# A change to a kernel

A Trainium2 kernel in raw Bass. Each change is traced through the code before it is run; then its result is given, and at the end why.

## The inputs

From the reference program:

~~~python
D_MODEL = 1024
BATCH = 1
SEQ = 512
DEPTH = 2
DEC_BATCH = 8
DEC_SEQ = 8
PAST_LEN = 256
PAGE_SIZE = 128
N_A = DEPTH // 2
N_B = DEPTH - N_A
CONV_W = 31
N_HEADS = 16
N_KV = 4
GROUP = N_HEADS // N_KV
HEAD_DIM = D_MODEL // N_HEADS
KV_W = N_KV * HEAD_DIM
Q_W = N_HEADS * HEAD_DIM
L_CMP = 32
STRIDE = 16
CMP_R = L_CMP // STRIDE
CMP_HID = 2 * HEAD_DIM
L_SEL = 64
TOP_N = 16
WINDOW = 512
Q_BLK = 128
D_FF = (8 * D_MODEL + 3 * 256 - 1) // (3 * 256) * 256
N_MOD = 6 * DEPTH + 4
EPS = 1e-6
FORCE = 1e3
NEG = -1e30
kernel_name = 'yoco_conformer_nsa_decoder_step'
~~~

The reference program's inputs, by name, type and shape:

~~~text
x_prompt: float32 [1, 512, 1024]
x_sample: float32 [8, 8, 1024]
cache_kv: float32 [20, 128, 4, 4, 64]
page_table: int32 [8, 2]
state_win: float32 [8, 256, 2, 4, 64]
state_conv: float32 [1, 8, 30, 1024]
c_prompt: float32 [1, 1024]
c_sample: float32 [8, 1024]
w_ada: float32 [1024, 16384]
b_ada: float32 [16384]
norm_g: float32 [2, 2, 1024]
conv_w_pw1: float32 [1, 1024, 2048]
conv_b_pw1: float32 [1, 2048]
conv_w_dw: float32 [1, 31, 1024]
conv_b_dw: float32 [1, 1024]
conv_ln_g: float32 [1, 1024]
conv_ln_b: float32 [1, 1024]
conv_w_pw2: float32 [1, 1024, 1024]
ffn_w_up: float32 [2, 1024, 5632]
ffn_w_down: float32 [2, 2816, 1024]
kv_norm_g: float32 [1024]
w_kv: float32 [1024, 1536]
w_cmp1: float32 [2, 32, 64, 128]
w_cmp2: float32 [2, 128, 64]
pe_cmp: float32 [2, 32, 64]
nsa_w_in: float32 [1, 1024, 1072]
nsa_w_o: float32 [1, 1024, 1024]
final_norm_g: float32 [1024]
~~~

## The kernel

This version passes the check below. Parts that the changes do not touch are left out, as marked.

~~~python
from contextlib import ExitStack
import concourse.bass as bass
from concourse import mybir
F32 = mybir.dt.float32
F32R = mybir.dt.float32r
I32 = mybir.dt.int32
ACT = mybir.ActivationFunctionType
ALU = mybir.AluOpType
AX = mybir.AxisListType
P = 128
D = 1024
DC = D // P
TP = 512
NB, NT = 8, 8
TS = NB * NT
T = TP + TS
# ... lines 17 to 30 left out
NKS = PAST + TS
# ... lines 32 to 34 left out
NORMS = [(R_NG, 0, 1), (R_NG + 8, 3, 4), (R_KVG, 12, 13), (R_NG + 16, 6, 7), (R_NG + 24, 9, 10), (R_FING, 14, 15)]
# ... lines 36 to 45 left out
def _ffn_units(layer):
    out = []
    for hf in range(2):
        for p in range(FHC):
            out += [(f"up{layer}", 0, DC, hf * FH + p * P, P), (f"up{layer}", 0, DC, FF + hf * FH + p * P, P)]
        out += [(f"down{layer}", hf * FH, FHC, m * P, P) for m in range(DC)]
# ... lines 52 to 64 left out
STEPS = (CW + 3) // 4
# ... lines 66 to 69 left out
STRIP = 512
N_STRIP = 16 * D // STRIP
STRIPS_FIRST = 4
# ... lines 73 to 79 left out
assert STRIPS_FIRST + STRIPS_AHEAD + sum(STRIP_PLAN) + STRIPS_TAIL + STRIPS_LN + STRIPS_PW2 == N_STRIP
RING_ADA = 3
# ... lines 82 to 146 left out
def build(nc, a, o, c):
    ctx = ExitStack()
    with ctx:
        sems = {}
        def S(name):
            if name not in sems:
                sems[name] = ctx.enter_context(nc.semaphore(name))
            return sems[name]
        base = [(nc.sbuf_base + 31) // 32 * 32]
        def at(name, shape, off, dt=F32):
            return nc.alloc_sbuf_tensor_at(name, shape, dt, offset=off)
        def place(name, shape, dt=F32):
            n = 4
            for s in shape[1:]:
                n *= s
            off = base[0]
            base[0] += (n + 31) // 32 * 32
            return at(name, shape, off, dt)
# ... lines 165 to 168 left out
        x = place("x", [P, DC, T])
# ... lines 170 to 206 left out
        mods = place("mods", [P, 16 * DC, 1 + NB])
        rA = region(RING_ADA * 4 * STRIP * 4)
        ada = at("ada", [P, RING_ADA, 4, STRIP], rA)
# ... lines 210 to 221 left out
        nmin = at("nmin", [P, 2, 12], o3 + 896)
        sums = at("sums", [P, 2, 12], o3 + 1024)
        wgt = at("wgt", [P, 2, 12], o3 + 1152)
        assert o3 + 1312 <= rA + RING_ADA * 4 * STRIP * 4
        CPk = at("CPk", [P, 8, 4, NKV, P // 8], rF + 12 * T * 4)
        CPv = at("CPv", [P, 8, 4, NKV, P // 8], rF + 12 * T * 4 + 8192)
        expd = at("expd", [3 * NH, 3, P], rH + 34816)
        Pp = at("Pp", [P, 2, 8, TP], rH)
        Pc = at("Pc", [P, 2, G, NCP], rH + 32768)
        Pcs = at("Pcs", [P, 2, 16], rH + 33792)
        So = at("So", [P, HD], rH + 33920)
        rT = region(2 * T * 4)
        t2 = at("t2", [P, 2, T], rT)
        Cs = [at(f"Cs{i}", [P, 2, 512], off_) for i, off_ in enumerate((rW + 10240, rW + 18432, rR + 10752))]
        Cw = [at(f"Cw{i}", [P, 2, 512], off_) for i, off_ in enumerate((rW + 14336, rW + 22528, rT))]
        rR2 = region(T * 4)
        r = at("r", [P, T], rR2)
        oTs = at("oTs", [P, DC, TS], rR2)
# ... lines 240 to 248 stand in the diff
        stage = at("stage", [P, 2, D], rG)
        P2 = at("P2", [P, 8, 2 * NKV, TP // 16], rG)
        vc_s = at("vc_s", [NCS, NB, NKV, HD], rG)
        taps4 = at("taps4", [P, 2, 4, STEPS, 32], rG)
        ident = place("ident", [P, P])
        ones = place("ones", [P, P])
        vT = place("vT", [P, R_END])
        wdT = place("wdT", [P, CW * DC])
        rB = region(P * 4)
# ... lines 258 to 264 stand in the diff
        acoef = place("acoef", [P, DC, 1 + NB])
        epst = place("epst", [P, 1])
        scrap = place("scrap", [P, 1])
        distc = place("distc", [P, 4, NCP])
        maskc = place("maskc", [P, NCP])
        tmask = place("tmask", [P, NT])
        tabc = place("tabc", [P, NCS])
        rtmp = place("rtmp", [P, 2, TS])
        pgt = place("pgt", [1, NB * NPG], I32)
        qsc = place("qsc", [P, DC])
        slk = place("slk", [P, NH])
        nminS = place("nminS", [P, 2, 3])
        sumsS = place("sumsS", [P, 2, 3])
        wgtS = place("wgtS", [P, 2, 3])
        assert base[0] <= nc.sbuf_usable_end, (base[0], nc.sbuf_usable_end)
        ps = ctx.enter_context(nc.psum_tensor("ps", [P, 8, 512], F32))
        def tile(u, w=P):
            s = 2 * (u % RING)
            return ps[0:w, s:s + 2, 0:HT]
        def halves(ap):
            return ap.rearrange("p (b t) -> p b t", b=2)
        def half(t_, h):
            return t_[:, h * HT:(h + 1) * HT]
        def statsh(h):
            return ps[:, 6 + h, 0:HT]
# ... lines 290 to 296 stand in the diff
        raw_in = [S(f"raw_in{i}") for i in range(RING)]
        hi_ready, lo_ready = S("hi_ready"), S("lo_ready")
        tile_done, tile_free = S("tile_done"), S("tile_free")
        ada_in = [S(f"ada_in{i}") for i in range(3)]
        ada_used, ada_row, ada_tr, ada_ev = S("ada_used"), S("ada_row"), S("ada_tr"), S("ada_ev")
        x_upd = S("x_upd")
        W = {"pw1": a["conv_w_pw1"][0], "pw2": a["conv_w_pw2"][0], "kv": a["w_kv"],
             "in": a["nsa_w_in"][0], "wo": a["nsa_w_o"][0],
             "up0": a["ffn_w_up"][0], "up1": a["ffn_w_up"][1],
             "down0": a["ffn_w_down"][0], "down1": a["ffn_w_down"][1]}
        wada = a["w_ada"].rearrange("(c p) n -> p c n", p=P)
        def load_unit(sp, u, shift=0):
            name, r0, K, c0, w = UNITS[u]
            slot = u % RING
            src = W[name][r0:r0 + K * P, :].rearrange("(c p) n -> p c n", p=P)
            sp.dma_start(raw[:, slot, 0:K, 0:w], src[:, :, bass.ds(c0 + shift, w)]).then_inc(raw_in[slot], 16)
        def load_ada(sp, n):
            if n >= RING_ADA:
                sp.wait_ge(ada_used, n - RING_ADA + 1)
            c0, k0 = ORDER[n // 2] * STRIP, n % 2 * 4
            sp.dma_start(ada[:, n % RING_ADA], wada[:, k0:k0 + 4, c0:c0 + STRIP]).then_inc(ada_in[n % RING_ADA], 16)
        SPLIT_AHEAD = 3
        xi_rows = [P, P, P, P, TS, 120, 120]
# ... lines 320 to 324 left out
        page_rows = a["cache_kv"].rearrange("n (q e) t h d -> n q e (t h d)", e=2)
        win_rows = a["state_win"].rearrange("b (q e) t h d -> b q e (t h d)", e=2)
        kvp = o["kv_prompt"].rearrange("n s t h d -> n s (t h d)")
        kvs = o["kv_sample"].rearrange("b s t h d -> (b s) (t h d)")
        wps = o["win_prompt"].rearrange("b (n s) t h d -> (b n) s (t h d)", s=P)
        wss = o["win_sample"].rearrange("b s t h d -> b s (t h d)")
        CMP_PLAN = {0: [], 1: [], 2: [("bias", 0), ("turn", 0), ("turn", 1)], 3: [("turn", 2), ("turn", 3)],
                    4: [("hidden", 0)], 5: [("keys", 0)], 6: [("turn", 4), ("turn", 5)], 7: [("turn", 6), ("turn", 7)],
                    8: [("hidden", 1)], 9: [("keys", 1)], 10: [("pairs", 0)], 11: [("prompt", 0), ("prompt_out", 0)]}
        RT_PLAN = {0: [], 1: [0], 2: [1, 2], 3: [3, 4], 4: [5, 6], 5: [7, 8], 6: [9, 10, 11], 7: [12, 13, 14]}
        def turned(eng, m):
            j = TURN[m]
            eng.wait_ge(S("pt_act") if j % 2 else S("pt_dve"), j // 2 + 1)
        def smp_done(eng):
            for par in range(2):
                mine = [b for b in range(NB) if TURN[("s_oturn", b, 0)] % 2 == par]
                if mine:
                    turned(eng, ("s_oturn", mine[-1], 0))
        block = ctx.enter_context(nc.Block())
# ... lines 344 to 350 stand in the diff
                while n_ada < min(n, 2 * N_STRIP):
                    load_ada(sp, n_ada)
                    n_ada += 1
            u_next = 0
            def unit():
                nonlocal u_next
                if u_next >= RING:
                    sp.wait_ge(lo_ready, u_next - RING + 1)
                load_unit(sp, u_next)
                u_next += 1
            strips(4)
            unit()
            unit()
            strips(8)
            unit()
            strips(9)
            unit()
            strips(11)
# ... lines 369 to 371 left out
            strips(2 * (STRIPS_FIRST + STRIPS_AHEAD) + RING_ADA)
# ... lines 373 to 378 left out
            def plain(to):
                nonlocal u_next
                while u_next < to:
                    sp.wait_ge(lo_ready, u_next - RING + 1)
                    load_unit(sp, u_next)
                    u_next += 1
            for layer in range(2):
                if layer:
                    plain(U_WO)
                    for b in range(NB):
                        if b < 2:
                            sp.wait_ge(tile_done, U_WO)
                        elif b == 2:
                            sp.wait_ge(S("gs_dve"), 2)
                            sp.wait_ge(S("pt_pe"), TURN[("p_gates", 0, 0)] + 1)
                        else:
                            sp.wait_ge(S("s_pv"), b - 2)
                        for pg in range(NPG):
                            page = sp.value_load(pgt[0:1, b * NPG + pg:b * NPG + pg + 1], min_val=0,
                                                 max_val=a["cache_kv"].shape[0] - 1)
                            n = PG // 2
                            sp.dma_start(Cs[b % 3][pg * n:(pg + 1) * n],
                                         page_rows[bass.ds(page, 1), :, :, 512:1024].rearrange("n q e f -> (n q) e f"))\
                                .then_inc(S(f"s_in{b % 3}"), 16)
                        sp.dma_start(Cw[b % 3][:], win_rows[b]).then_inc(S(f"s_in{b % 3}"), 16)
                    sp.wait_ge(S("s_pv"), NB)
                    plain(U_WO + RING)
                for hf in range(2):
                    u0 = U_FFN[layer] + hf * F_UNITS
                    plain(u0)
                    n = 2 * LOOP_PAIRS
                    with sp.Fori(0, LOOPS) as i:
                        for k in range(n):
                            sp.wait_ge(lo_ready, i * n + (u0 + k - RING + 1))
                            load_unit(sp, u0 + k, shift=i * (LOOP_PAIRS * P))
# ... lines 414 to 417 left out
        def _(pool):
# ... lines 419 to 434 left out
            nc.gpsimd.memset(cpad[:], 0.0).then_inc(S("const"), 1)
# ... lines 436 to 440 left out
            pool.wait_ge(ada_used, 2 * STRIPS_FIRST - 1)
# ... lines 442 to 446 left out
            for j in range(DC):
                if j >= 2:
                    pool.wait_ge(S("cs_pe"), j - 1)
                nc.gpsimd.tensor_tensor(taps4[:, j % 2], sel32[:].unsqueeze(1).unsqueeze(1).to_broadcast([P, 4, STEPS, 32]),
# ... lines 451 to 456 left out
            pool.wait_ge(ada_ev, 16 * DC)
# ... lines 458 to 498 left out
            for tb in range(5):
# ... lines 500 to 504 left out
                else:
                    pool.dma_start(kvs, stage[0:TS, 0, :]).then_inc(S("kv_out0"), 16)
# ... lines 507 to 528 left out
            for tb in range(5):
                n = P if tb < 4 else TS
# ... lines 531 to 535 left out
            pool.wait_ge(S("y_out0"), 48)
            pool.wait_ge(S("y_out1"), 32)
            pool.wait_ge(S("thru"), 16 * (1 + NB))
        @block.scalar
        def _(act):
            A = nc.scalar.activation
            def split_hi(u, ub=None):
                if u >= NU:
                    return
                K, w = UNITS[u][2], UNITS[u][4]
                if ub is None:
                    act.wait_ge(raw_in[u % RING], 16 * (u // RING + 1))
                    if u >= RING:
                        act.wait_ge(tile_done, u - RING + 1)
                else:
                    i, n = ub
                    act.wait_ge(raw_in[u % RING], i * (16 * n // RING) + 16 * (u // RING + 1))
                    act.wait_ge(tile_done, i * n + (u - RING + 1))
                A(wh[:, u % RING, 0:K, 0:w], raw[:, u % RING, 0:K, 0:w], ACT.Copy).then_inc(hi_ready, 1)
# ... lines 555 to 568 stand in the diff
                A(halves(r[:]), stats0, ACT.Sqrt, scale=1.0 / D, bias=epst[:]).then_inc(S("st_rms"), 1)
            def square(g, m):
                act.wait_ge(x_upd, DC * HALF_RES[g] + m + 1)
                if m >= 2:
                    act.wait_ge(S("st_add"), 5 * g + max(m - 2, 1))
                A(t2[:, m % 2, :], x[:, m, :], ACT.Square).then_inc(S("st_sq"), 1)
            def square_half(g, m, h):
                if h == 0:
                    act.wait_ge(S("x_half"), 2 * g + m - DC + 3)
                    act.wait_ge(S("st_add"), 5 * g + m - 2)
                else:
                    act.wait_ge(x_upd, DC * HALF_RES[g] + m + 1)
                A(half(t2[:, m % 2], h), half(x[:, m], h), ACT.Square).then_inc(S("st_sqh"), 1)
            def root_half(g, h):
                act.wait_ge(S("st_ck"), 2 * g + h + 1)
                A(half(r, h), statsh(h), ACT.Sqrt, scale=1.0 / D, bias=epst[:]).then_inc(S("st_rms"), 1)
            def hi_half(g, h, cc):
                k = HALF_NORM[g]
                n = HT if h == 0 else TP - HT
                act.wait_ge(S("n_t"), 2 * DC * g + DC * h + cc + 1)
                dst = Hh if k < 5 else xf
                A(dst[:, cc, h * HT:h * HT + n], t2[:, cc % 2, h * HT:h * HT + n], ACT.Identity,
                  bias=mods[:, NORMS[k][1] * DC + cc, 0:1]).then_inc(S("n_hi"), 1)
            def end_stage(g):
# ... lines 593 to 610 left out
                if g == 3:
                    for tb in range(2):
                        act.wait_ge(S("f_pe"), tb + 1)
                        A(stage[:, tb].rearrange("p (b f) -> p b f", b=2), ps[:, 2 * tb:2 * tb + 2, :], ACT.Copy).then_inc(S("fe_act"), 1)
                else:
                    act.wait_ge(S("n_s"), 3 * g + 3)
                    A(Hh[:, :, TP:T], fs[:], ACT.Copy).then_inc(S("n_hi"), 1)
                for cc in range(DC):
                    hi_half(g, 1, cc)
            def norm3_hi():
                act.wait_ge(tile_done, U_IN)
                act.wait_ge(S("n3_s"), 3)
                A(Hh[:, :, TP:T], fs[:], ACT.Copy).then_inc(S("n3_hi"), 1)
                for cc in range(DC):
                    act.wait_ge(S("n3_t"), cc + 1)
                    A(Hh[:, cc, 0:TP], t2[:, cc % 2, 0:TP], ACT.Identity,
                      bias=mods[:, NORMS[3][1] * DC + cc, 0:1]).then_inc(S("n3_hi"), 1)
# ... lines 628 to 643 left out
            A(cpad[:, :, 0:1 + NB], ps[:, 6, 0:72].rearrange("p (b k) -> p k b", k=DC), ACT.Copy).then_inc(S("vec_act"), 1)
            def block_out(bk, at_=1):
# ... lines 646 to 653 left out
                A(dst, src, ACT.Copy).then_inc(S("xi_act"), 1)
# ... lines 655 to 659 left out
            act.wait_ge(S("xi_dve"), 5)
            act.wait_ge(S("xi_act"), 5)
# ... lines 662 to 673 left out
            def norm0_smp(q):
                act.wait_ge(S("n0_s"), 3 * q + 3)
                A(Hh[:, 4 * q:4 * q + 4, TP:T], fs[:, 4 * q:4 * q + 4], ACT.Copy).then_inc(S("n0_hi"), 1)
            def norm0_hi(cc):
                act.wait_ge(S("n0_t"), cc + 1)
                A(Hh[:, cc, 0:TP], t2[:, cc % 2, 0:TP], ACT.Identity, bias=mods[:, cc, 0:1]).then_inc(S("n0_hi"), 1)
# ... lines 680 to 685 left out
            norm0_hi(3)
            split_hi(2)
            norm0_smp(1)
            for cc in range(4, DC):
                norm0_hi(cc)
            for h in range(2):
                block_out(5, h)
            def sample_rows(j):
                if j == 0:
                    act.wait_ge(S("wd4"), 2)
                    act.wait_ge(S("xi_act"), 9)
                act.wait_ge(tile_free, 2 * (j + 1))
                if j:
                    act.wait_ge(S("cs_pe"), j)
                for g in range(4):
                    for sh in range(4):
                        n = (CW - 1 + NT - sh) * NB
                        A(us4[32 * sh:32 * sh + 32, g, 0:n], u_s[32 * g:32 * g + 32, j, sh:, :].rearrange("p t b -> p (t b)"),
# ... lines 704 to 710 stand in the diff
                for k in range(2):
                    u = 2 * j + k
                    if STRIP_PLAN[u] > 1:
                        strip_out(s_, s_ - 1)
                        s_ += 1
                    if k == 1:
                        act.wait_ge(tile_done, u + 1)
                        if j >= 2:
                            act.wait_ge(tile_free, 2 * (j - 1))
                        else:
                            act.wait_ge(S("n0_lo"), 10)
                        A(halves(t2[:, j % 2, :]), tile(u), ACT.Sigmoid,
                          bias=vT[:, R_B1 + DC + j:R_B1 + DC + j + 1]).then_inc(S("sig"), 1)
                    if u == 1:
                        split_hi(3)
                        strip_out(s_, None)
                        for h in range(2):
                            block_out(6, h)
# ... lines 729 to 745 left out
            A(stage[0:CW - 1, 0, :].rearrange("p (b f) -> p b f", b=2), ps[0:CW - 1, 0:2, :], ACT.Copy).then_inc(S("cr_ev"), 1)
            A(stage[0:TS, 1, :].rearrange("p (b f) -> p b f", b=2), ps[0:TS, 2:4, :], ACT.Copy).then_inc(S("cr_ev"), 1)
            act.wait_ge(S("ln_pe"), DC)
            A(halves(mu[:]), stats0, ACT.Copy, scale=1.0 / D).then_inc(S("ln_mu"), 1)
# ... lines 750 to 753 left out
            A(halves(r[:]), stats0, ACT.Sqrt, scale=1.0 / D, bias=epst[:]).then_inc(S("ln_rms"), 1)
            strip_out(s_, s_ - 1)
            s_ += 1
            for cc in range(DC):
                act.wait_ge(S("ln_t"), cc + 1)
                A(y[:, cc, :], t2[:, cc % 2, :], ACT.Silu, scale=vT[:, R_LNG + cc:R_LNG + cc + 1],
                  bias=vT[:, R_LNB + cc:R_LNB + cc + 1]).then_inc(S("ln_s"), 1)
                act.wait_ge(S("ln_s"), cc + 1)
                A(Hh[:, cc, :], y[:, cc, :], ACT.Copy).then_inc(S("ln_hi"), 1)
# ... lines 763 to 770 left out
            def ffn(layer):
                act.wait_ge(S("n_lo"), 17 * (1 if layer == 0 else 3))
                for hf in range(2):
                    u0 = U_FFN[layer] + hf * F_UNITS
                    q0 = (2 * layer + hf) * FHC
                    for p in range(FHC):
# ... lines 777 to 785 left out
                        A(ah[:, p, :], t, ACT.Copy).then_inc(S("ff_hi"), 1)
                    for m in range(DC - 2 if hf else DC):
                        split_hi(u0 + 2 * FHC + m + SPLIT_AHEAD)
                        if hf:
# ... lines 790 to 793 left out
            def cmp_turn(b):
# ... lines 795 to 797 left out
                A(CPv[:, :, b % 4].rearrange("p f h n -> p h n f"),
                  ps[:, 7, :].rearrange("p (h n f) -> p h n f", h=NKV, f=8), ACT.Copy).then_inc(S("cp_act"), 1)
            def cmp_hidden(g2):
                n = 4 * NKV * NCS
                for t in range(2):
# ... lines 803 to 806 left out
                    A(dst, ps[:, 6 + t, 0:n], ACT.Silu, bias=peb[:, t:t + 1]).then_inc(S("hc"), 1)
            def cmp_bias():
                act.wait_ge(S("hp_pe"), 1)
                A(peb[:], ps[:, 6, 0:2], ACT.Copy).then_inc(S("hc"), 1)
                act.wait_ge(S("hc"), 1)
            def cmp_prompt():
                for t in range(2):
                    act.wait_ge(S("hp_pe"), 2 + t)
                    A(t2[:, 0, P * t:P * t + G * NCP], ps[:, 6 + t, 0:G * NCP], ACT.Silu, bias=peb[:, t:t + 1]).then_inc(S("hc"), 1)
            for f in range(12):
# ... lines 817 to 819 left out
                for what, arg in CMP_PLAN[f]:
                    if what == "bias":
# ... lines 822 to 828 left out
            def rows_out(k):
                tb, g3 = k // 3, k % 3
                n = P if tb < 4 else TS
# ... lines 832 to 838 left out
                A(dst, src, ACT.Copy).then_inc(S("rt_ev"), 1)
                if g3:
                    A(vrow[0:n, tb, g3 - 1].rearrange("p h d -> p (h d)"), src[:, 256:512], ACT.Copy).then_inc(S("rt_ev"), 1)
            norm3_hi()
            act.wait_ge(S("slopes"), 2 * NH)
            for t in range(DC):
# ... lines 845 to 848 left out
                A(halves(qT[:, t, :]), tile(u), ACT.Identity, scale=qsc[:, t:t + 1]).then_inc(S("q_act"), 1)
# ... lines 850 to 854 left out
            def exps(n, a):
                i = KVI(n)[1]
                L, k = P * (i + 1), SLOT[("score", n, a)]
                for par in range(2):
                    s = 2 * (2 * (a // 2) + par) + a % 2
                    act.wait_ge(S("sc"), 2 * k + par + 1)
                    A(Pp[:, n % 2, s, 0:L], Pp[:, n % 2, s, 0:L], ACT.Exp, scale=-1.0, bias=nmin[:, n % 2, s:s + 1],
                      accum_out=sums[:, n % 2, s:s + 1]).then_inc(S("pexp"), 1)
            def evacuate(m):
# ... lines 864 to 867 left out
                if what == "turn":
# ... lines 869 to 871 left out
                    A(PT[0:K, 1, :], src[0:K], ACT.Copy).then_inc(S("pt_act"), 1)
                elif what == "p_gates":
                    A(gates[:].rearrange("p i h r -> p i (h r)"),
                      src[:, 0:4 * 48].rearrange("p (i f) -> p i f", i=4), ACT.Copy).then_inc(S("pt_act"), 1)
                elif what == "vc":
                    A(vc_s[:, 2 * n:2 * n + 2].rearrange("p b h d -> p (b h d)"), src[0:NCS], ACT.Copy).then_inc(S("pt_act"), 1)
                elif what == "s_keys":
                    if n:
                        act.wait_ge(S("sc_pe"), SLOT[("s_score", n - 1, 0)] + 1)
                    A(KT[:, x_], src.rearrange("p (a e q) -> p a e q", a=2, e=2), ACT.Copy).then_inc(S("pt_act"), 1)
                elif what == "s_turn":
                    if n:
                        act.wait_ge(S("s_pv"), n)
                    A(PTs[:, 3 * x_:3 * x_ + 2].rearrange("p a q -> p (a q)"), src[:, 0:256], ACT.Copy).then_inc(S("s_pta"), 1)
                    if x_ == 0:
                        A(PTs[0:NCS, 6], src[0:NCS, 384:512], ACT.Copy).then_inc(S("s_pta"), 1)
                    A(PTs[0:TS, 3 * x_ + 2], src[0:TS, 256:384], ACT.Copy).then_inc(S("pt_act"), 1)
                elif what == "s_oturn":
                    q = src[0:HD, 0:P].rearrange("p (c r t) -> p c r t", c=DC, r=2)
                    A(oTs[0:HD, :, NT * n:NT * n + NT], q[:, :, 0], ACT.Copy).then_inc(S("o_smp"), 1)
                    A(oTs[HD:P, :, NT * n:NT * n + NT], q[:, :, 1], ACT.Copy).then_inc(S("pt_act"), 1)
            for at_, m in enumerate(ATT):
# ... lines 894 to 899 left out
                elif what == "s_score":
                    k = SLOT[m]
                    act.wait_ge(S("s_z"), 5 * n + 1)
                    A(Ps[:, n % 2, 0, :], Ps[:, n % 2, 0, :], ACT.Exp, scale=-1.0, bias=nminS[:, n % 2, 1:2],
                      accum_out=sumsS[:, n % 2, 1:2]).then_inc(S("s_exp"), 1)
                    act.wait_ge(S("sc"), 2 * k + 2)
                    A(Ps[:, n % 2, 1, :], Ps[:, n % 2, 1, :], ACT.Exp, scale=-1.0, bias=nminS[:, n % 2, 2:3],
                      accum_out=sumsS[:, n % 2, 2:3]).then_inc(S("s_exp"), 1)
                    act.wait_ge(S("s_z"), 5 * n + 3)
                    A(Pcs[:, n % 2, 0:NCS], Pcs[:, n % 2, 0:NCS], ACT.Exp, scale=-1.0, bias=nminS[:, n % 2, 0:1],
                      accum_out=sumsS[:, n % 2, 0:1]).then_inc(S("s_exp"), 1)
                elif what == "out" and ITEMS[n][0] == "prompt":
# ... lines 912 to 914 left out
                    A(Oh[:, 2 * kv:2 * kv + 2, P * i:P * i + P],
                      ps[:, 6 + n % 2, 0:2 * P].rearrange("p (g q) -> p g q", g=2), ACT.Copy).then_inc(S("o_hi"), 1)
                elif m in TURN and TURN[m] % 2:
                    evacuate(m)
                if at_ == SPLIT_WO:
                    smp_done(act)
                    A(Oh[:, :, TP:T], oTs[:], ACT.Copy).then_inc(S("os_hi"), 1)
# ... lines 922 to 929 left out
            for tb in range(2, 5):
                n = P if tb < 4 else TS
                act.wait_ge(S("f_pe"), tb + 1)
                act.wait_ge(S(f"y_out{tb % 2}"), 16 * (tb // 2))
                A(stage[0:n, tb % 2, 512:1024], ps[0:n, 2 * (tb % 3) + 1, :], ACT.Copy).then_inc(S("fe_act"), 1)
        @block.vector
        def _(dve):
# ... lines 937 to 946 left out
            def coefficients(k, n):
                g0, sh, sc = NORMS[k]
                dve.wait_ge(ada_ev, 2 * max(4 * (sh + 1), 4 * (sc + 1)))
                V.scalar_tensor_tensor(acoef[:], mods[:, sc * DC:(sc + 1) * DC, :], 1.0,
# ... lines 951 to 967 left out
            def residual_lo(g, m):
                gt = GATES[HALF_RES[g]] * DC + m
                dve.wait_ge(S("tile_half"), 2 * g + m - DC + 3)
                V.scalar_tensor_tensor(x[:, m, 0:HT], tile(end_unit(g) + m - DC + 2)[:, 0, :], mods[:, gt, 0:1],
                                       x[:, m, 0:HT], ALU.mult, ALU.add).then_inc(S("x_half"), 1)
            def residual_hi(g, m):
# ... lines 974 to 977 left out
                V.tensor_tensor(rtmp[:, m % 2, :].rearrange("p (b t) -> p b t", b=NB),
                                t[:, 1, HT - TS:HT].rearrange("p (b t) -> p b t", b=NB),
                                mods[:, gt, 1:].unsqueeze(2).to_broadcast([P, NB, NT]), ALU.mult).then_inc(S("r_s"), 1)
                V.scalar_tensor_tensor(x[:, m, HT:TP], t[:, 1, 0:TP - HT], mods[:, gt, 0:1], x[:, m, HT:TP],
# ... lines 982 to 984 left out
            def end_stage(g):
# ... lines 986 to 996 left out
                def low(h, cc):
                    n = HT if h == 0 else TP - HT
                    if k < 5:
                        dve.wait_ge(S("n_hi"), 17 * g + 9 * h + cc + 1)
                        V.scalar_tensor_tensor(Hl[:, cc, h * HT:h * HT + n], t2[:, cc % 2, h * HT:h * HT + n],
                                               mods[:, sh * DC + cc, 0:1], Hh[:, cc, h * HT:h * HT + n].bitcast(F32),
# ... lines 1003 to 1035 left out
                V.tensor_tensor(f3, f3, r[:, TP:T].unsqueeze(1).to_broadcast([P, DC, TS]), ALU.mult).then_inc(S("n_s"), 1)
                dve.wait_ge(S("n_s"), 3 * g + 2)
                V.tensor_tensor(f4, f4, per_seq(mods[:, sh * DC:(sh + 1) * DC, 1:]), ALU.add).then_inc(S("n_s"), 1)
# ... lines 1039 to 1047 left out
            def norm3():
# ... lines 1049 to 1054 left out
                V.tensor_tensor(fs[:], fs[:], r[:, TP:T].unsqueeze(1).to_broadcast([P, DC, TS]), ALU.mult).then_inc(S("n3_s"), 1)
                dve.wait_ge(S("n3_s"), 2)
                V.tensor_tensor(f4, f4, per_seq(mods[:, sh * DC:(sh + 1) * DC, 1:]), ALU.add).then_inc(S("n3_s"), 1)
# ... lines 1058 to 1066 left out
                for cc in range(DC):
                    dve.wait_ge(S("n3_hi"), cc + 2)
                    V.scalar_tensor_tensor(Hl[:, cc, 0:TP], t2[:, cc % 2, 0:TP], mods[:, sh * DC + cc, 0:1],
# ... lines 1070 to 1072 left out
            def residual(rs, m, u):
# ... lines 1074 to 1077 left out
                V.tensor_tensor(rtmp[:, m % 2, :].rearrange("p (b t) -> p b t", b=NB),
                                t[:, 1, HT - TS:HT].rearrange("p (b t) -> p b t", b=NB),
                                mods[:, g, 1:].unsqueeze(2).to_broadcast([P, NB, NT]), ALU.mult).then_inc(S("r_s"), 1)
                V.scalar_tensor_tensor(x[:, m, 0:HT], t[:, 0, :], mods[:, g, 0:1], x[:, m, 0:HT],
                                       ALU.mult, ALU.add).then_inc(S("r_p"), 1)
                V.scalar_tensor_tensor(x[:, m, HT:TP], t[:, 1, 0:TP - HT], mods[:, g, 0:1], x[:, m, HT:TP],
# ... lines 1084 to 1086 left out
            for bk in range(5):
                dve.wait_ge(S("xi_pe"), bk + 1)
                n = xi_rows[bk]
                V.tensor_copy(x[:, 0:4, bk * P:bk * P + n],
                              ps[:, 2 * ROW_BANK[bk], 0:4 * n].rearrange("p (c t) -> p c t", c=4)).then_inc(S("xi_dve"), 1)
            def add_squares(c0, c1):
                V.tensor_tensor(sqb[:, c0, :], sqb[:, c0, :], sqb[:, c1, :], ALU.add).then_inc(S("st_a0"), 1)
            for cc in (0, 4):
# ... lines 1095 to 1100 left out
                if cc == 0:
# ... lines 1102 to 1104 left out
                    V.tensor_copy(badaT[:], ps[:, 7, 384:512]).then_inc(S("vec_dve"), 1)
# ... lines 1106 to 1109 left out
            dve.wait_ge(S("xi_act"), 5)
            dve.wait_ge(S("xi_dve"), 5)
            dve.wait_ge(S("vec_dve"), 3)
            dve.wait_ge(S("st_r"), 1)
            def norm0(q):
                c4 = slice(4 * q, 4 * q + 4)
                dve.wait_ge(ada_ev, 8 * (q + 1))
                V.scalar_tensor_tensor(acoef[:, c4, :], mods[:, DC + 4 * q:DC + 4 * q + 4, :], 1.0,
# ... lines 1118 to 1126 left out
                V.tensor_tensor(fs[:, c4, :], fs[:, c4, :], r[:, TP:T].unsqueeze(1).to_broadcast([P, 4, TS]), ALU.mult).then_inc(S("n0_s"), 1)
                dve.wait_ge(S("n0_s"), 3 * q + 2)
                V.tensor_tensor(f4, f4, per_seq(mods[:, c4, 1:]), ALU.add).then_inc(S("n0_s"), 1)
# ... lines 1130 to 1134 left out
                def low(cc):
                    dve.wait_ge(S("n0_hi"), cc + q + 2)
                    V.scalar_tensor_tensor(Hl[:, cc, 0:TP], t2[:, cc % 2, 0:TP], mods[:, cc, 0:1],
# ... lines 1138 to 1220 left out
            dve.wait_ge(ada_ev, 8 * 3)
# ... lines 1222 to 1225 left out
            def ffn(layer):
                for hf in range(2):
                    u0 = U_FFN[layer] + hf * F_UNITS
                    q0 = (2 * layer + hf) * FHC
# ... lines 1230 to 1239 left out
                    dve.wait_ge(x_upd, DC * (1 + 3 * layer + hf))
                    for m in range(DC - 2 if hf else DC):
                        u = u0 + 2 * FHC + m
                        residual(1 + 3 * layer + hf, m, u)
                        split_lo(u + SPLIT_AHEAD)
                        if hf:
                            add_square(1 + 2 * layer, m)
            dve.wait_ge(ada_ev, 4 * N_STRIP)
# ... lines 1248 to 1382 left out
            def evacuate(m):
# ... lines 1384 to 1392 left out
                elif what == "s_gates":
                    tm = t2[:, 1, 0:3 * TS].rearrange("p (f t) -> p f t", t=NT)
                    V.tensor_tensor(tm, src[:, 0:3 * TS].rearrange("p (f t) -> p f t", t=NT),
# ... lines 1396 to 1404 left out
                elif what == "s_turn":
# ... lines 1406 to 1410 left out
                    V.tensor_copy(PTs[0:TS, 3 * x_ + 2], src[0:TS, 256:384]).then_inc(S("pt_dve"), 1)
# ... lines 1412 to 1458 left out
            for tb in range(2, 5):
                n = P if tb < 4 else TS
# ... lines 1461 to 1464 left out
        def _(pe):
            M = nc.tensor.matmul
            def tr(out, in_):
                return nc.tensor.transpose(out, in_, ident[0:in_.shape[0], 0:in_.shape[0]])
            def dense(u, hi, lo, ready=None, tiles=1, midway=None, ahead=None):
                K, w = UNITS[u][2], UNITS[u][4]
                pe.wait_ge(lo_ready, u + tiles)
                if u + tiles > RING:
                    pe.wait_ge(tile_free, u + tiles - RING)
                for k in range(K):
                    if ahead:
                        ahead(k)
                    if ready:
                        ready(k)
                    if midway and k == K // 2:
                        midway()
                    for v in range(u, u + tiles):
                        s = v % RING
                        for i, (wt, rt) in enumerate(((wh, hi), (wh, lo), (wl, hi))):
                            for h in range(2):
                                last = M(ps[0:w, 2 * s + h, 0:HT], wt[:, s, k, 0:w], rt[:, k, h * HT:(h + 1) * HT],
                                         start=(k == 0 and i == 0), stop=(k == K - 1 and i == 2))
                        if k == K - 1:
                            last.then_inc(tile_done, 1)
# ... lines 1489 to 1499 stand in the diff
                strip_half(s_, 1)
            convs = 0
            def turn_strip(s_):
                pe.wait_ge(ada_row, s_ + 1)
                if convs:
# ... lines 1505 to 1513 stand in the diff
                last.then_inc(done, 1)
            def stat_half(g, h):
                pe.wait_ge(S("st_addh"), 2 * g + h + 1)
                M(statsh(h), ones[:], half(mu, h), start=True, stop=False)
                pe.wait_ge(S("st_sqh"), 4 * g + 2 * h + 2)
                M(statsh(h), ones[:], half(t2[:, (DC - 1) % 2], h), start=False, stop=True).then_inc(S("st_ck"), 1)
            def block_of(u, k, h, hi, lo, K):
                s = u % RING
                for i, (wt, rt) in enumerate(((wh, hi), (wh, lo), (wl, hi))):
                    last = M(ps[:, 2 * s + h, 0:HT], wt[:, s, k, :], rt[:, k, h * HT:(h + 1) * HT],
                             start=(k == 0 and i == 0), stop=(k == K - 1 and i == 2))
                return last
            def last_pair(g, hi, lo):
                u0 = end_unit(g)
                K = UNITS[u0][2]
                for h in range(2):
                    for u in (u0, u0 + 1):
                        if h == 0:
# ... lines 1532 to 1538 left out
            def first_three(g):
                u0 = end_unit(g) + 2
                pe.wait_ge(lo_ready, u0 + 2)
                pe.wait_ge(tile_free, u0 + 2 - RING)
                for k in range(DC):
                    if k == 3:
                        stat_half(g, 1)
                    pe.wait_ge(S("n_lo"), 17 * g + k + 1)
                    for u in (u0, u0 + 1):
                        block_of(u, k, 0, Hh, Hl, DC)
                pe.wait_ge(lo_ready, u0 + 3)
                pe.wait_ge(tile_free, u0 + 3 - RING)
                for k in range(DC):
                    block_of(u0 + 2, k, 0, Hh, Hl, DC)
                for k in range(DC):
                    pe.wait_ge(S("n_lo"), 17 * g + 9 + k + 1)
                    for u in (u0, u0 + 1):
                        last = block_of(u, k, 1, Hh, Hl, DC)
                        if k == DC - 1:
                            last.then_inc(tile_done, 1)
                for k in range(DC):
                    last = block_of(u0 + 2, k, 1, Hh, Hl, DC)
# ... lines 1561 to 1567 stand in the diff
                n = xi_rows[bk]
                pe.wait_ge(S(f"xi_in{ROW_BUF[bk]}"), 16)
                if ROW_BANK[bk] in ROW_BANK[:bk]:
                    before = max(k for k in range(bk) if ROW_BANK[k] == ROW_BANK[bk])
                    if before < 5:
                        pe.wait_ge(S("xi_dve"), before + 1)
                    pe.wait_ge(S("xi_act"), before + 1 if before < 5 else 2 * before - 3)
                for cc in range(DC):
                    last = tr(ps[:, 2 * ROW_BANK[bk] + cc // 4, (cc % 4) * n:(cc % 4 + 1) * n],
                              rows_in(bk)[:, cc * P:(cc + 1) * P])
                last.then_inc(S("xi_pe"), 1)
            for bk in range(2):
                block_in(bk)
            pe.wait_ge(S("const"), 4)
            pe.wait_ge(S("vec_act"), 1)
            strip_half(0, 0)
            for bk in range(2, 5):
                block_in(bk)
            strip_half(0, 1)
            pe.wait_ge(S("vec_in"), 16 * 8)
            pe.wait_ge(S("wd_in"), 16 * 3)
            tr(ps[:, 7, 0:R_END], rows0[0:R_END, 0, :])
            tr(ps[:, 7, R_END:R_END + 124], rows0[0:124, 1, :])
            tr(ps[:, 7, R_END + 124:R_END + 248], rows0[0:124, 2, :])
            tr(ps[:, 7, 384:512], rows0[:, 3, :]).then_inc(S("vec_pe"), 1)
            strip_half(1, 0)
            strip_half(1, 1)
            pe.wait_ge(S("xi_dve"), 3)
            pe.wait_ge(S("xi_act"), 3)
# ... lines 1597 to 1609 left out
            pe.wait_ge(S("xi_dve"), 5)
            pe.wait_ge(S("xi_act"), 5)
            def normed0(cc):
                pe.wait_ge(S("n0_lo"), cc + 2 + cc // 4)
            def first_strips(k):
                if k == 1:
                    turn_strip(3)
                elif k == 4:
                    block_in(5)
                elif k == 6:
                    strip_half(4, 0)
            s_ = STRIPS_FIRST + STRIPS_AHEAD
            def next_strip():
                nonlocal s_
                strip(s_)
                turn_strip(s_ - 1)
                s_ += 1
            def sample_conv(j):
                pe.wait_ge(S("taps_in"), j + 1)
# ... lines 1629 to 1635 stand in the diff
            strip_half(4, 1)
            block_in(6)
            pe.wait_ge(S("xi_act"), 9)
            for u in range(2, U_PW2):
                dense(u, Hh, Hl, midway=next_strip if STRIP_PLAN[u] > 1 else None)
                if u in CONV_AT:
                    pe.wait_ge(ada_ev, 4 * (s_ - 1))
                    sample_conv(CONV_AT[u])
                    convs += 1
                if STRIP_PLAN[u]:
                    next_strip()
            pe.wait_ge(ada_ev, 4 * (s_ - 1))
            sample_conv(DC - 2)
            convs += 1
            next_strip()
            pe.wait_ge(tile_free, U_PW2)
            for cc in range(DC):
                tr(ps[0:CW - 1, cc // 4, (cc % 4) * P:(cc % 4 + 1) * P], u_p[:, cc, TP:TP + CW - 1])
            for cc in range(DC):
                last = tr(ps[0:TS, 2 + cc // 4, (cc % 4) * P:(cc % 4 + 1) * P],
# ... lines 1656 to 1662 left out
            pe.wait_ge(ada_ev, 4 * (s_ - 1))
# ... lines 1664 to 1691 left out
            def ffn(layer):
                for hf in range(2):
                    u0 = U_FFN[layer] + hf * F_UNITS
                    q0 = (2 * layer + hf) * FHC
                    if hf == 0:
                        first_three(2 * layer)
                    for p in range(RING * (hf == 0), 2 * FHC):
# ... lines 1699 to 1701 left out
                    updated(u0 + 2 * FHC, ah, al, 1 + 2 * layer if hf else None, ready, 1)
            ffn(0)
            w1s = (w1k, w1v)
            def cmp_bias():
                pe.wait_ge(S("w1_in"), 32)
                pe.wait_ge(S("st_rms"), 5)
                for t in range(2):
                    for j in range(LC // 2):
                        last = M(ps[:, 6, t:t + 1], w1s[t][:, j, :], vT[:, R_PE + 16 * t + j:R_PE + 16 * t + j + 1],
# ... lines 1711 to 1713 left out
            def cmp_turn(b):
# ... lines 1715 to 1721 left out
                for t in range(2):
                    for h in range(NKV):
                        last = tr(ps[:, 6 + t, h * P:(h + 1) * P], Cb[b % 2][:, NKV * t + h].rearrange("p e d -> p (e d)"))
                last.then_inc(S("ct_pe"), 1)
            def cmp_hidden(g2):
# ... lines 1727 to 1729 left out
                for t, cp in enumerate((CPk, CPv)):
                    for j in range(LC // 2):
                        last = M(ps[:, 6 + t, 0:n], w1s[t][:, j, :],
# ... lines 1733 to 1735 left out
            def cmp_keys(g2):
                n = 4 * NKV * NCS
                pe.wait_ge(S("hc"), 2 + 2 * g2)
                M(ps[0:HD, 6, 0:n], w2t[:, 0, :], t2[:, 1, 0:n], start=True, stop=True).then_inc(S("kc_pe"), 1)
            def cmp_prompt():
# ... lines 1741 to 1743 left out
                for t in range(2):
                    for j in range(LC // 2):
                        last = M(ps[:, 6 + t, 0:G * NCP], w1s[t][:, j, :],
# ... lines 1747 to 1749 left out
            def cmp_prompt_out():
                pe.wait_ge(S("hc"), 7)
                M(ps[0:HD, 6, 0:G * NCP], w2t[:, 0, :], t2[:, 0, 0:G * NCP], start=True, stop=True).then_inc(S("kc_pe"), 1)
                for h in range(NKV):
                    last = M(ps[0:NCP, 7, h * HD:(h + 1) * HD], t2[:, 0, P + h * NCP:P + (h + 1) * NCP], w2t[:, 1, :],
# ... lines 1755 to 1758 left out
            for f in range(12):
                if f >= RING:
                    dense(U_KV + f, Hh, Hl)
                for what, arg in CMP_PLAN[f]:
                    if what == "bias":
# ... lines 1764 to 1774 left out
            def rows(k):
                tb, g3 = k // 3, k % 3
                n = P if tb < 4 else TS
                if k >= 2:
                    pe.wait_ge(S("rt_ev"), 5 * ((k - 2) // 3) + (1, 3, 5)[(k - 2) % 3])
                for ff in range(4):
                    last = tr(ps[0:n, 6 + k % 2, ff * P:(ff + 1) * P], kvT[:, KV_SLOT[4 * g3 + ff], tb * P:tb * P + n])
# ... lines 1782 to 1789 left out
            def scores(n, a):
# ... lines 1791 to 1795 left out
                for par in range(2):
                    rows_ = slice(64 * par, 64 * par + 64)
                    keys = kvT if kv % 2 == par else Ksw
                    last = M(ps[:, 2 * (k % 2) + par, 0:L], qT[rows_, 2 * kv + a // 2, P * i:P * i + P],
                             keys[rows_, 2 * br + kv // 2, 0:L], start=True, stop=True)
                last.then_inc(S("sc_pe"), 1)
            def cmp_scores(n):
# ... lines 1803 to 1806 left out
                for g in range(G):
                    rows_ = slice(64 * (g % 2), 64 * (g % 2) + 64)
                    last = M(ps[:, 2 * (k % 2) + g % 2, g // 2 * NCP:(g // 2 + 1) * NCP], qT[rows_, 2 * kv + g // 2, P * i:P * i + P],
# ... lines 1810 to 1816 left out
            def turn(m):
# ... lines 1818 to 1825 left out
                for g in range(G):
                    src = Pp[:, n % 2, 2 * g + br, kb * P:(kb + 1) * P] if br < 2 else Pc[:, n % 2, g, :]
                    last = tr(ps[0:K, bank, g * P:(g + 1) * P], src)
                last.then_inc(S("pt_pe"), 1)
            def product(n, x_):
# ... lines 1831 to 1839 left out
                for par in range(2):
                    last = M(ps[64 * par:64 * par + 64, 6 + it % 2, 0:2 * P], v,
# ... lines 1842 to 1844 left out
            def s_keys(m):
# ... lines 1846 to 1849 left out
                for kp in range(2):
                    for par in range(2):
                        q = (2 * kp + par) * P
                        last = tr(ps[:, bank, q:q + P], rows_[b % 3][:, par, kp * P:(kp + 1) * P])
                last.then_inc(S("pt_pe"), 1)
            def s_scores(b):
# ... lines 1856 to 1862 left out
                for br in range(2):
                    for kv in range(NKV):
                        b64, o32 = 64 * (kv % 2), 32 * kv
                        M(ps[o32:o32 + 32, bank + br, 0:PAST], q[kv],
                          KT[b64:b64 + 64, br, kv // 2].rearrange("p e q -> p (e q)"), start=True, stop=True)
                    for kv in range(NKV):
                        b64, o32 = 64 * (kv % 2), 32 * kv
                        M(ps[o32:o32 + 32, bank + br, PAST:NKS], q[kv], kvT[b64:b64 + 64, 2 * br + kv // 2, TP:T],
                          start=True, stop=True)
                for kv in range(NKV):
                    b64, o32 = 64 * (kv % 2), 32 * kv
                    last = M(ps[o32:o32 + 32, bank, NKS:NKS + NCS], q[kv], kcT_s[b64:b64 + 64, kv // 2, b, :],
                             start=True, stop=True)
                last.then_inc(S("sc_pe"), 1)
            def s_turn(m):
# ... lines 1878 to 1882 left out
                for kb in range(3):
                    K = P if kb < 2 else TS
                    last = tr(ps[0:K, bank, kb * P:(kb + 1) * P], Ps[:, b % 2, br, kb * P:kb * P + K])
                if br == 0:
                    last = tr(ps[0:NCS, bank, 384:512], Pcs[:, b % 2, 0:NCS])
                last.then_inc(S("pt_pe"), 1)
            def s_product(b):
# ... lines 1890 to 1897 left out
                for x_ in range(7):
                    for kv in range(NKV):
# ... lines 1900 to 1902 left out
                        elif x_ % 3 == 2:
                            lhs, rhs = PTs[0:TS, x_, o32], vrow[0:TS, 4, x_ // 3, kv, :]
                        else:
                            lhs, rhs = PTs[:, x_, o32], (Cs, Cw)[x_ // 3][b % 3][:, x_ % 3, 256 + 64 * kv:320 + 64 * kv]
                        last = M(ps[o32, 6 + it % 2, 384:384 + HD], lhs, rhs, start=(x_ == 0), stop=(x_ == 6))
                last.then_inc(S("s_pv"), 1)
            def s_out_turn(m):
# ... lines 1910 to 1912 left out
                tr(ps[0:HD, bank, 0:P], So[:]).then_inc(S("pt_pe"), 1)
# ... lines 1914 to 1917 left out
            for m in ATT:
# ... lines 1919 to 1937 left out
                elif what == "s_gates":
# ... lines 1939 to 1941 left out
                    for br in range(3):
                        last = M(ps[:, bank, TS * br:TS * br + TS], expd[:, br, :], t2[0:3 * NH, 0, TP:T], start=True, stop=True)
                    last.then_inc(S("pt_pe"), 1)
                elif what == "p_gates":
                    bank = free_turn(m)
                    for i in range(4):
                        last = tr(ps[:, bank, 48 * i:48 * i + 48], t2[0:3 * NH, 0, P * i:P * i + P])
                    last.then_inc(S("pt_pe"), 1)
                elif what == "vc":
# ... lines 1951 to 1954 left out
                    for e_ in range(2):
                        for h in range(NKV):
                            q = NCS * (NKV * (2 * n + e_) + h)
                            last = M(ps[0:NCS, bank, e_ * 256 + HD * h:e_ * 256 + HD * h + HD],
# ... lines 1959 to 1964 left out
            def turn_final(tb, cc):
                n = P if tb < 4 else TS
                return tr(ps[0:n, 2 * (tb % 3) + cc // 4, (cc % 4) * P:(cc % 4 + 1) * P], xf[:, cc, tb * P:tb * P + n])
# ... lines 1968 to 1988 left out
def shape_constants():
# ... lines 1990 to 2011 left out
    sel = np.zeros((P, 1 + NB))
    for g in range(4):
        sel[32 * g + np.arange(1 + NB), np.arange(1 + NB)] = 1
    return {"ident": np.eye(P).astype(f), "sel": sel.astype(f), "dist": dist.astype(f), "distc": distc.astype(f),
# ... lines 2016 to 2035 left out
~~~

## The check

Each version is built for the chip and then run in the instruction-level simulator with its race detector on. The run must end, and the outputs must be finite and agree with the reference within bounds. A version can fail by a data race, a semaphore race, a deadlock, NaN or inf, wrong values, a read of memory that it has not written, or a refusal by the build. The simulator fills memory that was never written with NaN and refuses most reads of bytes that still belong to an earlier tile.

## Change 1, to the kernel above

~~~diff
--- before.py
+++ after.py
@@ -240,9 +240,8 @@
         rMu = region(T * 4)
         mu = at("mu", [P, T], rMu)
         dist = at("dist", [P, TP], rMu)
-        adarow = at("adarow", [P, STRIP], rMu)
         rS = region(DC * TS * 4)
-        ada_rows = (adarow, at("adarow2", [P, STRIP], rS))
+        ada_rows = [at(f"adarow{i}", [P, 4, P], (rMu, rS)[i]) for i in range(2)]
         fs = at("fs", [P, DC, TS], rS)
         qs = at("qs", [P, 2, NB, G, NT], rS)
         rG = region(2 * D * 4)
@@ -258,7 +257,6 @@
         badaT = at("badaT", [P, P], rB)
         w2t = at("w2t", [P, 2, HD], rB)
         cpad = place("cpad", [P, DC, 32])
-        sel = place("sel", [P, 1 + NB])
         sel32 = place("sel32", [P, 32])
         wd4 = place("wd4", [P, 4, STEPS, DC])
         peb = place("peb", [P, 2])
@@ -290,7 +288,9 @@
         def end_unit(g):
             return [U_PW2, U_FFN[0] + F_UNITS + 2 * FHC, U_WO, U_FFN[1] + F_UNITS + 2 * FHC][g] + DC - 2
         def row_of(s_):
-            return ada_rows[s_ >= STRIPS_FIRST + 2]
+            return ada_rows[s_ >= STRIPS_FIRST + 2][:, s_ % 4, :]
+        def strip_bank(s_):
+            return ps[:, 3 if s_ == 1 else 6, 0:P]
         def smp_cols(t_):
             return t_[:, 1, HT - TS:HT].rearrange("p (b t) -> p b t", b=NB)
         stats0 = ps[:, 4:6, 0:HT]
@@ -344,7 +344,6 @@
         @block.sync
         def _(sp):
             sp.dma_start(ident[:], c["ident"]).then_inc(S("id_in"), 16)
-            sp.dma_start(sel[:], c["sel"]).then_inc(S("id_in"), 16)
             n_ada = 0
             def strips(n):
                 nonlocal n_ada
@@ -555,14 +554,14 @@
             def strip_out(s_, turned):
                 if s_ is not None:
                     act.wait_ge(ada_used, 2 * s_ + 2)
-                    if s_:
-                        act.wait_ge(ada_tr, s_)
-                    A(row_of(s_)[:], ps[:, 6, :], ACT.Copy).then_inc(ada_row, 1)
+                    if s_ >= 4:
+                        act.wait_ge(ada_tr, s_ - 3)
+                    A(row_of(s_), strip_bank(s_), ACT.Copy).then_inc(ada_row, 1)
                 if turned is not None:
                     act.wait_ge(ada_tr, turned + 1)
                     for k in range(4):
                         q = 4 * ORDER[turned] + k
-                        A(mods[:, q, :], ps[:, 7, 16 * k:16 * k + 9], ACT.Identity, bias=badaT[:, q:q + 1]).then_inc(ada_ev, 1)
+                        A(mods[:, q, :], ps[:, 7, 32 * k:32 * k + 9], ACT.Identity, bias=badaT[:, q:q + 1]).then_inc(ada_ev, 1)
             def root0():
                 A(scrap[:], epst[:], ACT.Sqrt).then_inc(S("st_tb"), 1)
                 act.wait_ge(S("st_c0"), 2)
@@ -704,7 +703,7 @@
                           ACT.Copy).then_inc(S("us4_in"), 1)
             def sample_out(j):
                 act.wait_ge(S("cs_pe"), j + 1)
-                A(y[:, j, TP:T].rearrange("p (b t) -> p t b", b=NB), ps[:, 7, TS:2 * TS].rearrange("p (t b) -> p t b", b=NB),
+                A(y[:, j, TP:T].rearrange("p (b t) -> p t b", b=NB), ps[:, 7, 2 * P:2 * P + TS].rearrange("p (t b) -> p t b", b=NB),
                   ACT.Identity, bias=vT[:, R_BDW + j:R_BDW + j + 1]).then_inc(S("cs_ev"), 1)
             s_ = STRIPS_FIRST
             for j in range(DC):
@@ -1489,11 +1488,15 @@
             def strip_half(s_, hf):
                 n = 2 * s_ + hf
                 pe.wait_ge(ada_in[n % RING_ADA], 16 * (n // RING_ADA + 1))
-                if hf == 0 and s_:
-                    pe.wait_ge(ada_row, s_)
-                for g in range(4):
-                    last = M(ps[32 * g:32 * g + 32, 6, :], cpad[:, 4 * hf + g, :], ada[:, n % RING_ADA, g, :],
-                             start=(hf == 0), stop=(hf == 1))
+                if hf == 0 and s_ >= 2:
+                    pe.wait_ge(ada_row, s_ - (s_ == 2))
+                if hf == 0 and s_ == 1:
+                    pe.wait_ge(S("xi_dve"), 5)
+                    pe.wait_ge(S("xi_act"), 5)
+                for k in range(4):
+                    for g in range(4):
+                        last = M(strip_bank(s_)[32 * g:32 * g + 32], cpad[:, 4 * hf + k, :], ada[:, n % RING_ADA, k, g * P:g * P + P],
+                                 start=(hf == 0 and k == 0), stop=(hf == 1 and k == 3))
                 last.then_inc(ada_used, 1)
             def strip(s_):
                 strip_half(s_, 0)
@@ -1505,9 +1508,7 @@
                     pe.wait_ge(S("cs_ev"), convs)
                 if s_:
                     pe.wait_ge(ada_ev, 4 * s_)
-                for k in range(4):
-                    last = M(ps[:, 7, 16 * k:16 * k + 9], row_of(s_)[:, P * k:P * k + P], sel[:], start=True, stop=True)
-                last.then_inc(ada_tr, 1)
+                tr(ps[:, 7, 0:P], row_of(s_)).then_inc(ada_tr, 1)
             def sum_chunk(src, cc, done, n=DC, bank=6):
                 for h in range(2):
                     last = M(ps[:, bank + h, 0:HT], ones[:], src[:, h * HT:(h + 1) * HT], start=(cc == 0), stop=(cc == n - 1))
@@ -1561,7 +1562,7 @@
                 last.then_inc(tile_done, 1)
             def normed3(cc):
                 pe.wait_ge(S("n3_lo"), cc + 2)
-            pe.wait_ge(S("id_in"), 32)
+            pe.wait_ge(S("id_in"), 16)
             pe.wait_ge(S("c_silu"), 1)
             tr(ps[:, 6, 0:72], rows0[0:72, 4, :]).then_inc(S("c_pe"), 1)
             def block_in(bk):
@@ -1629,7 +1630,7 @@
                 pe.wait_ge(S("us4_in"), 16 * (j + 1))
                 for i in range(STEPS):
                     for g in range(4):
-                        last = M(ps[32 * g:32 * g + 32, 7, TS:2 * TS], taps4[:, j % 2, g, i, :],
+                        last = M(ps[32 * g:32 * g + 32, 7, 2 * P:2 * P + TS], taps4[:, j % 2, g, i, :],
                                  us4[:, g, 4 * i * NB:(4 * i + NT) * NB], start=(i == 0), stop=(i == STEPS - 1))
                 last.then_inc(S("cs_pe"), 1)
             dense(0, Hh, Hl, normed0, tiles=2, ahead=first_strips)
~~~

### Trace

1. The hunks, in order.
- H1: `ada_rows` become `adarow0`/`adarow1`, shape [P,4,P], at `rMu` and `rS`.
- H2, H4: the `sel` tile and its DMA (`id_in` += 16) go.
- H3: `row_of(s_)` is slot `s_ % 4`; `strip_bank` is bank 3 for strip 1, else bank 6, columns 0:128.
- H5: `strip_out` waits `ada_tr >= s_-3` only for `s_ >= 4`; `mods` reads bank 7 at columns `32*k`.
- H6, H10: the sample convolution moves to bank 7, columns 256:320.
- H7: `strip_half` has new waits and 16 matmuls per half.
- H8: `turn_strip` is one transpose into bank 7, columns 0:128.
- H9: the `id_in` wait goes from 32 to 16.

2. Space and `id_in`. A [P,4,P] fp32 tile is 2048 bytes per partition, as [P,512] was. It fits `rMu` (576·4 = 2304) and fills `rS` (8·64·4 = 2048). `place` shrinks. The printed increments of `id_in` fall from two to one, and PE waits for 16, which is `ident` landed. Other users of `sel` or `id_in`, if any, are in lines left out; `shape_constants` still makes an unused `sel`.

3. Arithmetic. Is the full contraction still summed? Column group g gets `cpad[:, 4*hf+k, :]` (K=128, M=32) against `ada[:, slot, k, g*128:g*128+128]`, over k = 0..3 and hf = 0..1, so all 8 chunks. Output partition 32g+j, column f is row j of weight column g·128+f. The transpose puts it at partition f, column 32g+j. `strip_out` reads `32*k:32*k+9` into `mods[:, 4*ORDER[turned]+k, :]`, feature chunk k of the strip, as before. Columns 9..31 of `cpad` are zero from the memset, so all 128 partitions are written and finite.

4. Accumulation flags. `start` is set at hf=0, k=0 for each g. The Trainium skill, "PSUM — Partial Sum Buffer", states that a first matmul clears the bits of the whole bank on only the quadrants it writes, so the four groups, one quadrant each, stay independent. Does anything clear the bank between halves? Strip 0: `block_in(2..4)` run between, as before, on banks `2*ROW_BANK`, `+1`. Strip 1: the halves are adjacent. The four row-0 matmuls are column tiles, not row tiles, so sharing a bank is legal. The transpose is fp32 SBUF into PSUM with `ident[0:128,0:128]`, also legal.

5. Strip 1 in bank 3, earlier users. Bank 3 is the upper bank of `block_in` with ROW_BANK 1, read by ACT's `block_out`. `strip_half(1,0)` waits `xi_dve >= 5` and `xi_act >= 5`, so blocks 0..4 are evacuated. Is that a cycle? DVE's five `xi_dve` copies need only `xi_pe` 1..5, issued by PE before. ACT's five `block_out` calls sit in 655–659, just ahead of ACT's own `act.wait_ge(S("xi_act"), 5)`. A cycle needs ACT to wait there on strip 1 or later PE work; `strip_out(0)` needs only `ada_used >= 2`, which PE gives before strip 1. Those lines are left out; the printed ones show no cycle.

6. Strip 1 in bank 3, later users. ACT reads bank 3 in `strip_out(1)` and raises `ada_row` to 2. The next PE writer must follow that.
- `strip_half(2,0)` waits `ada_row >= 2-1 = 1`, covering the read of strip 0 from bank 6, its own bank.
- `strip_half(3,0)` waits `ada_row >= 3`, covering strips 1 and 2.
- `dense(0, tiles=2)` writes banks 0..3. It comes after 1597–1609, and `first_strips` begins at `turn_strip(3)` and `strip_half(4,0)`, so strips 2, 3 and turns 0..2 precede it. `turn_strip(1)` waits `ada_row >= 2`. Closed by either wait.
- The first norm's sum: `root0` reads `stats0`, banks 4:6, not bank 3. The earlier wait on `xi_*` 3 before it points at the banks of block 2. The call itself is left out.
- Bank 6 between strip 0 and its read: the dropped `ada_row >= 1` wait before strip 1 guarded bank 6, which strip 1 no longer writes.

7. SBUF rows, write after read. Buffers: strips 0..5 use `adarow0` slots 0,1,2,3,0,1; strips 6.. use `adarow1` slots 2,3,0,1,… N_STRIP = 16·1024/512 = 32.
- s=0..3: fresh slots, no wait needed among strips.
- s=4: waits `ada_tr >= 1`, turn 0 done, slot 0 free. s=5: `>= 2`, slot 1.
- s=17: `>= 14`, turn 13, slot 1. s=31: `>= 28`, turn 27, slot 3.
`ada_tr` is still one increment per turn, attached to the transpose. `turn_strip` waits `ada_row >= s_+1` before reading its slot, so each slot is written under its own name first.

8. Aliases: did the dropped `ada_tr >= s_` wait order more?
- `adarow1` shares `rS` with `fs`. The first write is strip 6, in ACT's j loop. The last norm-0 readers of `fs` are ACT's `norm0_smp(1)` and DVE's low part. PE's `dense(0)` waits `n0_lo` up to 7+2+1 = 10 at k=7; strip 6 is issued on PE after it, and ACT waits `ada_used >= 14`. DVE's reads close through `n0_lo`. ACT's read precedes `n0_hi`, which DVE's `low` waits on (`cc+q+2`, up to 10), so it closes too.
- `adarow0` shares `rMu` with `mu`. Old and new both write it from strip 0 to strip 5, and the last read is turn 5. The LN write of `mu` waits `ln_pe`, from later PE work. Whether norm 0 uses `mu` early is in lines left out; the passing version overwrote bytes 0..2047 at each of those strips.

9. Bank 7. The turn writes 0:128 and the convolution 256:320, disjoint. `turn_strip` still waits `cs_ev >= convs` and `ada_ev >= 4*s_`; `sample_conv` is preceded by `ada_ev >= 4*(s_-1)`, all turns so far read. ACT's `sample_out` waits `cs_pe >= j+1` and reads the same new columns. The convolution's groups open with `start` at i=0, and its loop holds no transpose. Turn 0 against the vector transposes: turn 0 overwrites 0:128 where 0:57 was touched before, in the same bank; its guard is left out, and a bank-level guard does not depend on width. Later stats in bank 7, in `stat_half`, follow its `st_addh` and `st_sqh` waits, which are unchanged.

10. Counts. `ada_used` rises once per half, `ada_row` once per strip, `ada_ev` four times per turn, all unchanged, so the SP and Pool waits keep their meaning. MATMULs complete in program order per the Trainium skill, "TensorE: Matmul & The Clock Gate", so the increment on `last` covers all 16.

11. Weighing. No printed line gives a fault. The riskiest new access is strip 1's write to bank 3. It is closed before by `pe.wait_ge(S("xi_dve"), 5)` and `pe.wait_ge(S("xi_act"), 5)`, and after by the `ada_row` waits in `turn_strip(1)` and `strip_half(3,0)`. The residual risk is a cycle or race in ACT's lines 655–673, which are left out. The version is expected to pass.

Verdict before the run: it passes the check (chance of passing: 77 in 100).

### Result

The version passed the check.

## Why change 1 passed

A near version failed with a data race:

~~~text
PsumBankConflict: PSUM bank conflict (core 0): Activation READ(ps) and the earlier PE WRITE(ps) both use PSUM bank 6, partitions 0-31, and nothing orders them: the earlier instruction is PE instruction #82 and engine Activation is only synchronized with PE instructions through #73.
Prior Instruction I-7182 :  PE Matmult out=[dt.float32@ps_set+3200:[[4096, 32], [1, 128]]] in=[dt.float32@ada_79_set+4608:[[6144, 128], [1, 128]], dt.float32@cpad_125_set+32:[[256, 128], [1, 32]]] start_tensor_calc=False stop_tensor_calc=False tile_size=(128, 32) tile_position=(0, 0) 
[cut]
~~~

From that version to this one:

~~~diff
--- before.py
+++ after.py
@@ -291,5 +291,5 @@
             return ada_rows[s_ >= STRIPS_FIRST + 2][:, s_ % 4, :]
         def strip_bank(s_):
-            return ps[:, 6, s_ % 2 * P:s_ % 2 * P + P]
+            return ps[:, 3 if s_ == 1 else 6, 0:P]
         def smp_cols(t_):
             return t_[:, 1, HT - TS:HT].rearrange("p (b t) -> p b t", b=NB)
@@ -1490,5 +1490,8 @@
                 pe.wait_ge(ada_in[n % RING_ADA], 16 * (n // RING_ADA + 1))
                 if hf == 0 and s_ >= 2:
-                    pe.wait_ge(ada_row, s_ - 1)
+                    pe.wait_ge(ada_row, s_ - (s_ == 2))
+                if hf == 0 and s_ == 1:
+                    pe.wait_ge(S("xi_dve"), 5)
+                    pe.wait_ge(S("xi_act"), 5)
                 for k in range(4):
                     for g in range(4):
~~~

The weak place is strip 1, which TensorE starts without waiting for ScalarE's copy of strip 0. `ps[:, 3 if s_ == 1 else 6, 0:P]` makes that safe: the write goes to bank 3 while the read is in bank 6.

The near version put odd strips in columns 128:256 of bank 6. Its message fits. `ps_set+3200` is 6·512+128, `ada_79_set+4608` is slot 2, k=1, g=0, and `cpad_125_set+32` is chunk 1. So I-7182 is in `strip_half(1, 0)`. Counting PE work gives 1+16+16+24+16 = 73 at the end of `strip_half(0, 1)`, and 73+4+5 = 82. The message gives the reader as an Activation read of bank 6 synchronized through #73, and its instruction line is cut. The printed read that matches is `strip_out` of strip 0, which waits `ada_used >= 2`, met at #73.

The rule is in the message and in the Trainium skill, "PSUM — Partial Sum Buffer": two engines on one bank and quadrant collide even at disjoint columns, with wrong reads measured on trn2. The kernel before the change also used bank 6, protected by `pe.wait_ge(ada_row, s_)` for every `s_` from 1.

Strip 1's write to bank 3 is ordered after the reads of row blocks 0 to 4 by the `xi_dve` and `xi_act` waits for 5. `s_ - (s_ == 2)` makes each later strip follow the read of the previous bank 6 strip. No run shown keeps bank 3 and removes these waits, and the pass is a simulator result, not a chip result.

The trace in hindsight. Step 6 decided it: strip 1 no longer writes bank 6, so the dropped `ada_row >= 1` wait is not needed, and the waits for 1 at strip 2 and 3 at strip 3 cover the earlier reads. Step 5 closed the earlier users of bank 3.

Several steps rested on left-out lines or guesses: step 2 on other users of `sel` and `id_in`, steps 4 and 5 on `ROW_BANK` and the place of the `block_out` calls, step 6 on the banks of the first norm's sum, step 8 on early use of `mu`, and step 9 on the guard of turn 0. The pass settles these doubts for the simulated run only.

To carry over. When a change drops or loosens the wait between a TensorE write to PSUM and another engine's read, and nothing else orders them, check that the two accesses fall in different banks or quadrants, since disjoint columns of one bank still collide. Then list the earlier and later users of any bank newly borrowed and find the wait for each.
